# A change to a kernel

A Trainium2 kernel in Tile. Each change is traced through the code before it is run; then its result is given, and at the end why.

## The inputs

From the reference program:

~~~python
D_MODEL = 1024
BATCH = 1
SEQ = 256
DEPTH = 1
GRID_W = 64
CTX_LEN = 256
MIX_WIDTH = D_MODEL // 2
HEAD_DIM = 64
GQA_HEADS = MIX_WIDTH // HEAD_DIM
GQA_KV_HEADS = GQA_HEADS // 4
NA_HEADS = MIX_WIDTH // HEAD_DIM
NA_WIN_ROWS = 8
NA_WIN_COLS = 16
FOURIER_WIDTH = MIX_WIDTH
FOURIER_GROUPS = 4
FOURIER_GROUP_DIM = FOURIER_WIDTH // FOURIER_GROUPS
CONV_WIDTH = MIX_WIDTH
CONV_KERNEL = 31
N_BRANCHES = 4
N_EXPERTS = 16
N_EXPERT_GROUPS = 4
EXPERTS_PER_GROUP = N_EXPERTS // N_EXPERT_GROUPS
TOP_K = 2
EXPERT_FF = D_MODEL // 2
Q_BLOCK = 128
ROPE_THETA = 10000.0
EPS = 1e-6
ATTN_SCALE = HEAD_DIM ** -0.5
GQA_Q_WIDTH = GQA_HEADS * HEAD_DIM
GQA_KV_WIDTH = GQA_KV_HEADS * HEAD_DIM
NA_WIDTH = NA_HEADS * HEAD_DIM
PROJ_SIZES = (GQA_Q_WIDTH, GQA_KV_WIDTH, GQA_KV_WIDTH, NA_WIDTH, NA_WIDTH, NA_WIDTH,
              FOURIER_WIDTH, 2 * CONV_WIDTH, N_BRANCHES * D_MODEL)
PROJ_SPLITS = tuple(int(v) for v in np.cumsum(PROJ_SIZES)[:-1])
def setup_inputs(seed: int = 0) -> dict:
    key = jax.random.key(seed)
    ks = jax.random.split(key, 22)
    D = D_MODEL
    def nrm(k, shape, std):
        return jax.random.normal(k, shape, jnp.float32) * std
    return {
        "x": nrm(ks[0], (BATCH, SEQ, D), 1.0),
        "c": nrm(ks[1], (BATCH, D), 1.0),
        "ctx": nrm(ks[2], (BATCH, CTX_LEN, D), 1.0),
        "c_ctx": nrm(ks[3], (D,), 1.0),
        "w_mod": nrm(ks[4], (DEPTH, D, 6 * D), 0.5 * D ** -0.5),
        "b_mod": nrm(ks[5], (DEPTH, 6 * D), 0.02),
        "norm1_g": 1.0 + nrm(ks[6], (DEPTH, D), 0.02),
        "norm2_g": 1.0 + nrm(ks[7], (DEPTH, D), 0.02),
        "w_in": nrm(ks[8], (DEPTH, D, IN_WIDTH), D ** -0.5),
        "q_norm_g": 1.0 + nrm(ks[9], (DEPTH, HEAD_DIM), 0.02),
        "k_norm_g": 1.0 + nrm(ks[10], (DEPTH, HEAD_DIM), 0.02),
        "na_rpb": nrm(ks[11], (DEPTH, NA_HEADS, 2 * NA_WIN_ROWS - 1, 2 * NA_WIN_COLS - 1), 0.02),
        "conv_w": nrm(ks[12], (DEPTH, CONV_KERNEL, CONV_WIDTH), CONV_KERNEL ** -0.5),
        "conv_b": nrm(ks[13], (DEPTH, CONV_WIDTH), 0.01),
        "conv_norm_g": 1.0 + nrm(ks[14], (DEPTH, CONV_WIDTH), 0.02),
        "w_branch": nrm(ks[15], (DEPTH, N_BRANCHES, MIX_WIDTH, D), MIX_WIDTH ** -0.5),
        "w_out": nrm(ks[16], (DEPTH, D, D), D ** -0.5),
        "w_router": nrm(ks[17], (D, N_EXPERTS), D ** -0.5),
        "router_bias": nrm(ks[18], (N_EXPERTS,), 0.01),
        "w_expert_gu": nrm(ks[19], (DEPTH, N_EXPERTS, D, 2 * EXPERT_FF), D ** -0.5),
        "w_expert_down": nrm(ks[20], (DEPTH, N_EXPERTS, EXPERT_FF, D), EXPERT_FF ** -0.5),
        "final_norm_g": 1.0 + nrm(ks[21], (D,), 0.02),
    }
def setup_inputs(seed=0):
    import zlib
    import numpy as np
    out = dict(_drawn_inputs(seed))
    spreads = {}
    factors = {'norm1_g': 5.516,
     'q_norm_g': 5.938,
     'k_norm_g': 8.0,
     'na_rpb': 64.0,
     'conv_b': 28.343,
     'conv_norm_g': 38.879,
     'final_norm_g': 7.511,
     'norm2_g': 7.797,
     'router_bias': 3.606}
    for name, (base, spread) in spreads.items():
        noise = np.random.default_rng([zlib.crc32(name.encode()), seed]).standard_normal(out[name].shape)
        drawn = base * np.exp(spread * noise) if base else spread * noise
        out[name] = __import__('jax').numpy.asarray(drawn.astype(out[name].dtype))
    for name, factor in factors.items():
        out[name] = (out[name] * factor).astype(out[name].dtype)
    return out
~~~

## The kernel

This version passes the check below. Parts that the changes do not touch are left out, as marked.

~~~python
from contextlib import ExitStack
import numpy as np
import concourse.bass as bass
import concourse.tile as tile
from concourse import mybir
from concourse._compat import with_exitstack
F32 = mybir.dt.float32
F32R = mybir.dt.float32r
I32 = mybir.dt.int32
BF16 = mybir.dt.bfloat16
AF = mybir.ActivationFunctionType
ALU = mybir.AluOpType
AX = mybir.AxisListType
ET = mybir.EngineType
PSUM = bass.MemoryType.PSUM
P = 128
D = 1024
S = 256
NK = D // P
NT = S // P
# ... lines 21 to 25 left out
NE = 16
FF = 512
CAP = 64
# ... lines 29 to 35 left out
for _n, _w in (
    ("cc", 16), ("n1g", 8), ("n2g", 8), ("ident", 128), ("iota", CAP), ("mhalf", 2), ("slot", 4), ("rep", 128), ("blk4", 4),
    ("pow2", 48), ("bm", 48),
    ("convw", 4 * KC), ("convb", 4), ("convg", 4), ("ones", 128), ("tri", 128), ("ropec", 128), ("ropes", 128), ("qg", 64),
    ("qgs", 64), ("kg", 64), ("kgs", 64), ("wr", 128), ("rb8", 32), ("low4", 128),
):
# ... lines 42 to 47 stand in the diff
    V, SC, G, PE = nc.vector, nc.scalar, nc.gpsimd, nc.tensor
    def dump(name, ap):
        if dbg is not None and name in dbg:
            nc.gpsimd.dma_start(dbg[name], ap)
    N_W, N_H = 4, 9
    cp = ctx.enter_context(tc.tile_pool(name="cp", bufs=1))
    small = ctx.enter_context(tc.tile_pool(name="small", bufs=4))
# ... lines 55 to 62 left out
    def mm_t(name):
        return pt("mm", name)
    def sc_t(name):
        return pt("sc", name)
    def tr_t(name):
        return pt("tr", name)
# ... lines 69 to 75 left out
    ident = pks("ident")
    mhalf = pks("mhalf")
    ones = pks("ones")
    xs = cp.tile([P, NT, D], F32, name="xs")
# ... lines 80 to 86 left out
    def rstd_of(dst, ssum, n, cols):
        G.tensor_scalar(dst, ssum, 1.0 / n, EPS, op0=ALU.mult, op1=ALU.add)
        G.tensor_tensor(dst, dst, mhalf[:, 0:1].to_broadcast([P, cols]) if cols > 2 else mhalf[:, :cols], op=ALU.pow)
    rp = ctx.enter_context(tc.tile_pool(name="rp", bufs=1))
# ... lines 91 to 105 left out
    def t4(name, shape, dt=F32):
# ... lines 107 to 109 left out
    def t2(name, shape=(P, 512), dt=F32, tag="t2", bufs=7):
# ... lines 111 to 118 left out
    SC.activation(cth, cc, AF.Tanh, scale=0.5)
    csil = mp.tile([P, NK, 32], F32, name="csil")
    V.memset(csil, 0.0)
    V.scalar_tensor_tensor(cth, cth, 1.0, cc, op0=ALU.add, op1=ALU.mult)
    V.tensor_scalar_mul(csil[:, :, 0:2], cth, 0.5)
    bm = pks("bm").rearrange("p (s j b) -> p s j b", s=3, j=4)
    def mod_set(s, out):
# ... lines 126 to 134 left out
        for h in range(2):
            (V.tensor_copy if h else SC.copy)(m[:, 256 * h : 256 * h + 256], acc[:, 256 * h : 256 * h + 256])
        t = tr_t(f"mt_{s}")
        for b in range(4):
            PE.transpose(t[:, 128 * b : 128 * (b + 1)], m[:, 128 * b : 128 * (b + 1)], ident)
        mt = small.tile([P, 4, 4, 2], F32, name=f"mc_{s}", tag="mc", bufs=2)
        V.tensor_tensor(mt.rearrange("p j b r -> p b j r"), t.rearrange("p (b j r) -> p b j r", b=4, j=4)[:, :, :, 0:2],
                        bm[:, s].rearrange("p j b -> p b j").unsqueeze(3).to_broadcast([P, 4, 4, 2]), op=ALU.add)
        out.append(mt)
    def mod_sums(i, res):
        acc = mp.tile([P, D], F32, name=f"acc{i}", tag="macc", bufs=1)
        for k2 in range(NK // 2):
            wm = wp.tile([P, 2, D], F32, tag="w", name=f"wv{i}_{k2}")
            nc.sync.dma_start(wm, A["w_mod"][2 * P * k2 : 2 * P * (k2 + 1), D * i : D * (i + 1)]
                              .rearrange("(k p) n -> p k n", p=P))
            for k in (2 * k2, 2 * k2 + 1):
                for j in range(2):
                    s = slice(512 * j, 512 * j + 512)
                    if k == 0:
                        V.tensor_scalar_mul(acc[:, s], wm[:, k % 2, s], csil[:, k, 0:1])
                    else:
                        V.scalar_tensor_tensor(acc[:, s], wm[:, k % 2, s], csil[:, k, 0:1], acc[:, s],
                                               op0=ALU.mult, op1=ALU.add)
                yield
        res.append(acc)
    def mod_cols(i, dst):
        res = []
# ... lines 162 to 168 stand in the diff
        ssum = small.tile([P, NT], F32, name=f"ss{name}", tag="ss")
        for t in range(NT):
            SC.activation(xT[:, 1024 * t : 1024 * (t + 1)], src[:, t, :], AF.Square, accum_out=ssum[:, t : t + 1])
        rstd = small.tile([P, NT], F32, name=f"rs{name}", tag="rs")
        rstd_of(rstd, ssum, D, NT)
        for t in range(NT):
            V.tensor_scalar_mul(dst[:, t, :], src[:, t, :], rstd[:, t : t + 1])
        for kk in range(4):
            tp = tr_t(f"xtr{name}{kk}")
            for k2 in range(2):
                for t in range(NT):
                    PE.transpose(tp[:, 256 * k2 + 128 * t : 256 * k2 + 128 * (t + 1)],
                                 dst[:, t, (2 * kk + k2) * P : (2 * kk + k2 + 1) * P], ident)
            (SC.copy if kk % 2 else V.tensor_copy)(xT[:, 512 * kk : 512 * (kk + 1)], tp)
        return xT.rearrange("p (k t) -> p k t", k=NK)
    H = []
    def modulated(xT, r, name):
        hi = big(f"hhi{name}", F32R).rearrange("p (k t) -> p k t", k=NK)
        lo = big(f"hlo{name}", F32R).rearrange("p (k t) -> p k t", k=NK)
        for k in range(NK):
            f = xT[:, k, :]
            if k % 2 == 0:
                V.tensor_scalar(f, f, a1[:, k, r : r + 1], sh1[:, k, r : r + 1], op0=ALU.mult, op1=ALU.add)
            else:
                SC.activation(f, f, AF.Identity, scale=a1[:, k, r : r + 1], bias=sh1[:, k, r : r + 1])
# ... lines 194 to 215 left out
    def stream(src, kt, name, sub=V.tensor_tensor):
# ... lines 217 to 227 left out
    def product(src, kt, targets, name, ws=None):
# ... lines 229 to 243 left out
    def in_cols(c0, name, kind, rs=(0,), ws=None):
# ... lines 245 to 261 left out
    def rest_of_mod():
        yield from mod_cols(4, a2)
        V.scalar_tensor_tensor(a2, a2, 1.0, pks("n2g"), op0=ALU.add, op1=ALU.mult)
        yield from mod_cols(3, sh2)
        wr = pks("wr").rearrange("p (k e) -> p k e", k=NK)
        V.tensor_tensor(wr2, wr, a2.unsqueeze(2).to_broadcast([P, NK, NE]), op=ALU.mult)
# ... lines 268 to 272 left out
        res = []
# ... lines 274 to 293 left out
        V.tensor_tensor(dst, src, tmp, op=ALU.add)
# ... lines 295 to 297 left out
        V.tensor_reduce(dst, sq, axis=AX.X, op=ALU.add)
        rstd_of(dst, dst, HD, nh)
    def split(hi, lo, src, scale=None):
        if scale is None:
            SC.copy(hi, src)
            V.tensor_sub(lo, src, hi.bitcast(F32))
        else:
            SC.activation(hi, src, AF.Copy, scale=scale)
            V.scalar_tensor_tensor(lo, src, scale, hi.bitcast(F32), op0=ALU.mult, op1=ALU.subtract)
    def stacked(dst, lower, upper, eng):
        for h in range(2):
            own, other = slice(64 * h, 64 * h + 64), slice(64 - 64 * h, 128 - 64 * h)
            eng[0](dst(h)[own], lower[own])
            eng[1](dst(h)[other], upper[own])
    qG = big("qG", F32R).rearrange("p (g i q) -> p g i q", g=2, i=4)
# ... lines 313 to 317 left out
    for t in range(NT):
        qq = t2(f"qq{t}", (P, NH, HD))
        for c in range(2):
            SC.copy(qq[:, 4 * c : 4 * c + 4, :], gq[c][:, 256 * t : 256 * t + 256].rearrange("p (h d) -> p h d", h=4))
        head_rstd(qs[:, t, :], qq, NH, f"q{t}")
        G.tensor_scalar_mul(qs[:, t, :], qs[:, t, :], HD ** -0.5)
# ... lines 324 to 326 left out
        tp = tr_t(f"qtr{t}")
        for i in range(4):
            PE.transpose(tp[:, 128 * i : 128 * (i + 1)], qr[:, i].rearrange("p g d -> p (g d)"), ident)
        qhl = [t2(f"q{v}{t}", (P, 4, P), F32R, "st", 2) for v in "hl"]
        split(*qhl, tp.rearrange("p (i q) -> p i q", i=4))
# ... lines 332 to 338 stand in the diff
        for t in range(NT):
            kt = 2 * r + t
            acc = gkv[r][:, 256 * t : 256 * t + 256]
            SC.copy(vg[:, kt, :], acc[:, 128:256])
            kk = bp.tile([P, 2, HD], F32, name=f"kk{kt}", tag="kk", bufs=2)
            SC.copy(kk, acc[:, :128].rearrange("p (h d) -> p h d", h=2))
            kr = small.tile([P, 2], F32, name=f"kr{kt}", tag="kr")
            head_rstd(kr, kk, 2, f"k{kt}")
            kn = bp.tile([P, 2, HD], F32, name=f"kn{kt}", tag="kn", bufs=2)
            for h in range(2):
                V.tensor_scalar_mul(kk[:, h, :], kk[:, h, :], kr[:, h : h + 1])
            if r == 0:
                rope(kn, kk, "k", t, 2)
            else:
                V.tensor_tensor(kn, kk, pks("kg").unsqueeze(1).to_broadcast([P, 2, HD]), op=ALU.mult)
# ... lines 354 to 360 stand in the diff
    G.memset(zp[:, :, 0 : KC // 2], 0.0)
    G.memset(zp[:, :, KC // 2 + S :], 0.0)
    tb = t4("tb", (P, CT, S))
    for c in range(2):
        acc, = in_cols(3328 + 256 * c, f"cb{c}", ch_major)
        SC.activation(tb[:, 2 * c : 2 * c + 2, :], halves(acc), AF.Tanh, scale=0.5)
    cv = t4("cv", (P, CT, S))
    convw = pks("convw").rearrange("p (c k) -> p c k", c=CT)
    for c in range(2):
        acc, = in_cols(2816 + 256 * c, f"ca{c}", ch_major)
        V.scalar_tensor_tensor(zp[:, 2 * c : 2 * c + 2, KC // 2 : KC // 2 + S], tb[:, 2 * c : 2 * c + 2, :], 1.0,
                               halves(acc), op0=ALU.add, op1=ALU.mult)
    def conv_taps():
        for ct in range(CT):
            V.tensor_scalar_mul(cv[:, ct, :], zp[:, ct, 0:S], convw[:, ct, 0:1])
            for j in range(1, KC):
                V.scalar_tensor_tensor(cv[:, ct, :], zp[:, ct, j : j + S], convw[:, ct, j : j + 1], cv[:, ct, :],
                                       op0=ALU.mult, op1=ALU.add)
                yield
            V.tensor_scalar(cv[:, ct, :], cv[:, ct, :], 0.5, pks("convb")[:, ct : ct + 1], op0=ALU.mult, op1=ALU.add)
    taps = conv_taps()
    aside.append((1, 0, 4, taps))
    def attention(name, q_of, k_of, v_of, scale_of, bias, y):
        yhi, ylo = y
        for m in range(NH // 2):
# ... lines 386 to 416 left out
            for t in range(NT):
                for kt in range(4):
                    for hh in range(2):
                        PE.matmul(o[64 * hh : 64 * hh + 64, 128 * t : 128 * t + 128], v_of(2 * m + hh, kt),
                                  PTs[hh][t][:, 128 * kt : 128 * kt + 128], start=(kt == 0), stop=(kt == 3))
            split(yhi[:, m, :], ylo[:, m, :], o[:, :S])
# ... lines 423 to 426 left out
    for c in range(2):
        accs = in_cols(1280 + 256 * c, f"nk{c}", ch_major, (0, 1))
        for r in range(2):
            m, s = slice(2 * c, 2 * c + 2), slice(256 * r, 256 * r + 256)
            khl = [t2(f"nk{v}{c}{r}", (P, 2, S), F32R, "st", 2) for v in "hl"]
            split(*khl, halves(accs[r]))
            stacked(lambda h: kTn[h][:, m, s], *khl, (SC.copy, SC.copy))
    vn = big("vn").rearrange("p (k c) -> p k c", k=4)
    for c in range(2):
        accs = in_cols(1792 + 256 * c, f"nv{c}", tok_major, (0, 1))
        for r in range(2):
            SC.copy(vn[:, 2 * r : 2 * r + 2, 256 * c : 256 * c + 256], halves(accs[r]))
    def half(h, i):
# ... lines 440 to 447 stand in the diff
    qN = big("qN", F32R).rearrange("p (h m q) -> p h m q", h=2, m=4)
    qNl = t4("qNl", (P, 4, S), F32R)
    for c in range(2):
        acc, = in_cols(768 + 256 * c, f"nq{c}", ch_major)
        m = slice(2 * c, 2 * c + 2)
        qh = t2(f"nqh{c}", (P, 2, S), F32R, "st", 2)
        split(qh, qNl[:, m, :], halves(acc), HD ** -0.5)
        stacked(lambda h: qN[:, h, m, :], qh, qh, (SC.copy, SC.copy))
    uf = t4("uf", (P, NT, MIX))
    for c in range(2):
        acc, = in_cols(2304 + 256 * c, f"fu{c}", tok_major)
        SC.copy(uf[:, :, 256 * c : 256 * c + 256], halves(acc))
    y1 = new_y(1)
    attention("n",
              lambda h, t, i: (qNl[half(h % 2, 1)] if i else qN[:, h % 2])[:, h // 2, 128 * t : 128 * t + 128],
              lambda h, i: kTn[h % 2][half(h % 2, i), h // 2, :],
              lambda h, kt: vn[:, kt, 64 * h : 64 * h + 64],
# ... lines 465 to 490 left out
    def conv_post():
# ... lines 492 to 498 left out
        for t in range(NT):
            for ct in range(CT):
                PE.matmul(ss[:, 2 * t : 2 * t + 2], sq[:, 256 * ct + 128 * t : 256 * ct + 128 * t + 128],
                          ones[:, 0:2], start=(ct == 0), stop=(ct == CT - 1))
        rs = small.tile([P, NT], F32, name="crs", tag="rs")
        V.tensor_copy(rs, ss[:, 0:4].rearrange("p (t r) -> p t r", r=2)[:, :, 0])
        rstd_of(rs, rs, MIX, NT)
        bc = tr_t("cbc")
        for t in range(NT):
            PE.matmul(bc[:, 128 * t : 128 * t + 128], rs[:, t : t + 1].to_broadcast([P, P]), ident,
                      start=True, stop=True)
        hg = small.tile([P, CT], F32, name="chg", tag="chg", bufs=1)
        G.tensor_scalar_mul(hg, pks("convg"), 0.5)
        V.tensor_tensor(cv, cv, bc[:, :S].unsqueeze(1).to_broadcast([P, CT, S]), op=ALU.mult)
        for ct in range(CT):
            SC.activation(th[:, ct, :], cv[:, ct, :], AF.Tanh, scale=hg[:, ct : ct + 1])
            V.scalar_tensor_tensor(cv[:, ct, :], th[:, ct, :], 1.0, cv[:, ct, :], op0=ALU.add, op1=ALU.mult)
            split(y[0][:, ct, :], y[1][:, ct, :], cv[:, ct, :], hg[:, ct : ct + 1])
        dump("y3", y[0].bitcast(F32))
        return y
    units = "hhhh22222hhhwwww"
    pools = dict(h=(hp, "h"), w=(wp, "w"))
    n_units = [0]
    W = {}
# ... lines 523 to 529 stand in the diff
            pair, r = divmod(n_units[0], 12)
            pool, tag = pools[units[n_units[0] % len(units)]]
            n_units[0] += 1
            e, q = 2 * pair + r % 2, r // 2
# ... lines 534 to 538 left out
    for n, get in ((0, lambda: y0), (1, lambda: y1), (2, fourier), (3, conv_post)):
        if n == 2:
            g1row = big("g1row")
            nc.gpsimd.dma_start(g1row[:, :D], A["b_mod"][2 * D : 3 * D].unsqueeze(0).to_broadcast([P, D]))
# ... lines 543 to 547 left out
        for half in range(2):
            gts = []
            for c in range(2):
                acc, = in_cols(3840 + 1024 * n + 512 * half + 256 * c, f"gl{n}{half}{c}", ch_major)
                gt = gp.tile([P, 512], F32, name=f"gt{n}{half}{c}", tag="gt")
                SC.activation(gt, acc, AF.Tanh, scale=0.5)
# ... lines 554 to 558 left out
            for c in range(2):
                k0 = 4 * half + 2 * c
# ... lines 561 to 563 left out
                else:
                    V.scalar_tensor_tensor(gts[c], gts[c], 1.0, zs[c], op0=ALU.add, op1=ALU.mult)
                    G.tensor_tensor(mt, mt, gts[c], op=ALU.add)
# ... lines 567 to 572 left out
    for k in range(NK):
        split(mh[:, k, :], ml[:, k, :], merged[:, k, :], 0.5)
    for j in range(2):
        t = tr_t(f"g1r{j}")
        PE.matmul(t, ones, g1acc[0][:, 512 * j : 512 * (j + 1)], start=True, stop=True)
        V.tensor_tensor(g1row[:, 512 * j : 512 * (j + 1)], g1row[:, 512 * j : 512 * (j + 1)], t, op=ALU.add)
    lg = [pt("md", "logits0"), sc_t("logits1")]
    ssp = small.tile([P, NT, 4], F32, name="ssp", tag="ssp", bufs=1)
    for c in range(4):
# ... lines 582 to 584 left out
        cs = slice(256 * c, 256 * c + 256)
        for t in range(NT):
            xc = xs[:, t, cs]
            tmp = gp.tile([P, 512], F32, name=f"xo{c}{t}", tag="gt")
            V.tensor_tensor(tmp[:, :256], accs[t][:, :256], g1row[:, cs], op=ALU.mult)
# ... lines 590 to 596 stand in the diff
                kk = 2 * c + k
                PE.matmul(lg[t][:, :NE], tmp[:, 256 + 128 * k : 256 + 128 * (k + 1)], wr2[:, kk, :],
                          start=(kk == 0), stop=(kk == NK - 1))
    dump("x2", xs)
# ... lines 601 to 603 left out
    V.tensor_reduce(rstd, ssp, axis=AX.X, op=ALU.add)
    rstd_of(rstd, rstd, D, NT)
    scr = rp.tile([P, NT, NE], F32, name="scr")
    for t in range(NT):
        V.scalar_tensor_tensor(scr[:, t, :], lg[t][:, :NE], rstd[:, t : t + 1], crow, op0=ALU.mult, op1=ALU.add)
    last_exp = SC.activation(scr, scr, AF.Exp, scale=-1.0)
    V.tensor_scalar(scr, scr, 1.0, None, op0=ALU.add)
# ... lines 611 to 614 left out
    V.tensor_tensor(sel2, scr.rearrange("p t (g i) -> p (t g) i", g=NG).unsqueeze(2).to_broadcast([P, N8, 2, 4]),
                    pks("rb8").rearrange("p (n i) -> p n i", i=4).unsqueeze(2).to_broadcast([P, N8, 2, 4]), op=ALU.add)
# ... lines 617 to 620 left out
    def scr_t(*shape):
# ... lines 622 to 631 left out
        V.tensor_tensor(gt, vj, vi, op=ALU.is_gt)
        V.tensor_tensor(eq, vj, vi, op=ALU.is_equal)
        gf, ef = (v.rearrange("p n i j -> p (n i j)") for v in (gt, eq))
        V.tensor_tensor(ef, ef, low4[:, : 16 * n], op=ALU.mult)
        V.tensor_tensor(gf, gf, ef, op=ALU.add)
        rk = rp.tile([P, n, 4], F32, name=f"rk_{name}")
        V.tensor_reduce(rk, gt, axis=AX.X, op=ALU.add)
        return rk
    two = scr_t(N8, 2, 4)
    flat = sel2.rearrange("p n r i -> p n (r i)")
    for d in range(2):
        V.tensor_tensor(two[:, :, d, :], sel, flat[:, :, d + 1 : d + 5], op=ALU.add)
    gsum = rp.tile([P, N8], F32, name="gsum")
    V.tensor_reduce(gsum, two.rearrange("p n d i -> p n (d i)"), axis=AX.X, op=ALU.max)
# ... lines 646 to 650 left out
    last_route = V.scalar_tensor_tensor(mask, rk, 1.5, gsel.unsqueeze(2).to_broadcast([P, N8, 4]),
                                        op0=ALU.is_lt, op1=ALU.mult)
    maskv = mask.rearrange("p (t g) i -> p t (g i)", t=NT)
    cum = tr_t("cum")
    for t in range(NT):
        for t2_ in range(t + 1):
            PE.matmul(cum[:, NE * t : NE * t + NE], tri16 if t2_ == t else ones16, maskv[:, t2_, :],
                      start=(t2_ == 0), stop=(t2_ == t))
    for t in range(NT):
        PE.matmul(cum[:, NE * NT : NE * NT + NE], ones16, maskv[:, t, :], start=(t == 0), stop=(t == NT - 1))
    key = rp.tile([P, NT, NE], F32, name="key")
    V.tensor_tensor(key, cum[:, : NT * NE].rearrange("p (t e) -> p t e", t=NT), maskv, op=ALU.mult)
    key16 = rp.tile([P, NT, NE], BF16, name="key16")
    G.tensor_copy(key16, key)
    cntf = rp.tile([P, NE], F32, name="cntf")
    V.tensor_copy(cntf, cum[:, NT * NE : NT * NE + NE])
# ... lines 667 to 681 stand in the diff
    set_banks(ctx, "psB", gu=2, y=2, sc=2, tr=2)
    iota = pks("iota")
    def mm(*a, **k):
        tc.keep_in_program_order(PE.matmul(*a, **k))
    def tr(*a):
        tc.keep_in_program_order(PE.transpose(*a))
    ep = ctx.enter_context(tc.tile_pool(name="ep", bufs=2, reuse_waits="tile"))
    zero16 = rp.tile([P, 2], BF16, name="zero16")
    G.memset(zero16, 0.0)
    rep4 = rp.tile([P, P], F32R, name="rep4")
    G.tensor_copy(rep4, pks("rep"))
    last_oh = []
    def onehot(name, cols, first, tag, bufs):
        res = []
        for t in range(NT):
            kv = cols(t)
            ne = kv.shape[-1]
            oh = ep.tile([P, 4 if tag == "oh" else 1, CAP], F32R, name=f"oh{name}{t}", tag=f"{tag}{t}", bufs=bufs)[:, :ne, :]
            if first == 0:
                last_oh[:] = [V.tensor_tensor(oh, iota.unsqueeze(1).to_broadcast([P, ne, CAP]),
                                              kv.unsqueeze(2).to_broadcast([P, ne, CAP]), op=ALU.is_equal)]
            else:
                for c in range(ne):
                    V.scalar_tensor_tensor(oh[:, c, :], iota, float(first + CAP * c), kv[:, c : c + 1].to_broadcast([P, CAP]),
                                           op0=ALU.add, op1=ALU.is_equal)
            res.append(oh.rearrange("p e s -> p (e s)"))
        return res
    def modulated2(dst, src, k):
        if k % 2:
            SC.activation(dst, src, AF.Identity, scale=a2[:, k : k + 1], bias=sh2[:, k : k + 1])
        else:
            V.tensor_scalar(dst, src, a2[:, k : k + 1], sh2[:, k : k + 1], op0=ALU.mult, op1=ALU.add)
    def gather_step(hg, oh, k, name):
        n = oh[0].shape[-1]
        g = (sc_t if k % 2 else tr_t)(f"ga{name}{k}")[:, :n]
# ... lines 717 to 723 stand in the diff
        for k in ks:
            for e, (gu, slots) in enumerate(members):
                wv = gu[k].rearrange("p (a j n) -> p a j n", a=2, j=2)
                for p in range(2):
                    r = 64 * p + 32 * e
                    mm(acc[r : r + 32, :].rearrange("p (a n) -> p a n", a=2), slots(k), wv[:, :, p, :],
                       start=(k == 0), stop=(k == NK - 1))
            beside(k)
    def hidden(si, acc):
        n = si.shape[-1]
        SC.activation(si, acc[:, :n], AF.Silu)
# ... lines 735 to 741 stand in the diff
                for p in range(2):
                    r = 64 * (f // 2) + 32 * e
                    d = 64 * p + 32 * e
                    h = p ^ flip
                    mm(y[d : d + 32, :], hT[:, f % 2, r : r + 32], dn[f][:, 512 * h : 512 * h + 512], start=(f == 0), stop=(f == 3))
    def gated(ys, y, gsl, flip, yh, yl):
        V.scalar_tensor_tensor(ys, y, gsl, G2[flip], op0=ALU.mult, op1=ALU.mult)
        for p in range(2):
            r = slice(64 * p, 64 * p + 64)
            split(yh[r, p ^ flip, :], yl[r, p ^ flip, :], ys[r, :])
    def scatter(name, t, j, parts):
        o = sc_t(f"sc{name}{t}{j}")
        for i, (a, b) in enumerate(parts):
            mm(o, a[:, 128 * t : 128 * t + 128], b, start=(i == 0), stop=(i == len(parts) - 1))
        ao = xs[:, t, 512 * j : 512 * j + 512]
        V.tensor_tensor(ao, ao, o, op=ALU.add)
    def places(name, lhs):
        tp = tr_t(f"ot{name}")[:, :S]
        for t in range(NT):
            mm(tp[:, 128 * t : 128 * t + 128], lhs(t), ident16, start=True, stop=True)
        return tp
    def compared(tp, c, name, tag="oTv", bufs=1):
        ohT = ep.tile([P, S], F32R, name=f"oT{name}", tag=tag, bufs=bufs)
        V.tensor_scalar(ohT, tp, pks("slot")[:, c : c + 1], None, op0=ALU.is_equal)
# ... lines 766 to 778 left out
        tp = tr_t(f"gs{pair}")
# ... lines 780 to 791 left out
    def key_rows(pair):
        kr = ep.tile([P, NT, 2, 2, SB], BF16, name=f"kr{pair}", tag="kr", bufs=1)
        for t in range(NT):
            G.tensor_copy(kr[:, t], key16[:, t, 2 * pair : 2 * pair + 2].unsqueeze(1).unsqueeze(3).to_broadcast([P, 2, 2, SB]))
        return kr
    def more_gather(e):
        oh = onehot(f"v{e}", lambda t: key[:, t, e : e + 1], CAP, "ohv", 1)
        rows = ep.tile([P, 2, 512], F32, name=f"rw{e}", tag="ys", bufs=1)
        for h in range(2):
            g = sc_t(f"gav{e}{h}")
            i = 0
            for t in range(NT):
                for src in (xh, xl):
                    mm(g[:CAP, :], oh[t], src[:, t, 512 * h : 512 * h + 512], start=(i == 0), stop=(i == 2 * NT - 1))
                    i += 1
            (V.tensor_copy if h else SC.copy)(rows[:CAP, h, :], g[:CAP, :])
        tp = tr_t(f"gsv{e}")
        for p in range(2):
            for t in range(NT):
                mm(tp[64 * p : 64 * p + 64, 0:2], oh[t].bitcast(F32), gate[:, t, e : e + 1].to_broadcast([P, 2]),
                   start=(t == 0), stop=(t == NT - 1))
        gsl = ep.tile([P, 1], F32, name=f"gslv{e}", tag="gslv", bufs=4)
        V.tensor_copy(gsl, tp[:, 0:1])
        hg = ep.tile([P, NK, CAP], F32, name=f"hgv{e}", tag="hgv", bufs=2)
# ... lines 816 to 822 stand in the diff
    def more_up(e, hg):
        acc = pt("y", f"guv{e}")
        for k in range(NK):
            wv = W[e][0][k].rearrange("p (a j n) -> p a j n", a=2, j=2)
            for p in range(2):
                mm(acc[64 * p : 64 * p + 64, :].rearrange("p (a n) -> p a n", a=2), hg[:, k, :], wv[:, :, p, :],
                   start=(k == 0), stop=(k == NK - 1))
        si = ep.tile([P, 256], F32, name=f"siv{e}", tag="siv", bufs=2)
        hidden(si, acc)
        return si
    def more_down(e, gsl, si):
        tp = tr_t(f"htv{e}")
        turn_hidden(tp, si)
        hT = ep.tile([P, 2, 128], F32, name=f"hTv{e}", tag="hTv", bufs=1)
        V.tensor_copy(hT.rearrange("p c s -> p (c s)"), tp[:, :256])
        ohT = compared(places(f"v{e}", lambda t: key16[:, t, e : e + 1].to_broadcast([P, P])), 2, f"v{e}")
        y = pt("gu", f"yv{e}")
        for f in range(4):
            r = 64 * (f // 2)
            for p in range(2):
                mm(y[64 * p : 64 * p + 64, :], hT[:, f % 2, r : r + 64], W[e][1][f][:, 512 * p : 512 * p + 512],
                   start=(f == 0), stop=(f == 3))
        ys = ep.tile([P, 2, 512], F32, name=f"ysv{e}", tag="ys", bufs=1)[:, 0, :]
        Y = [ep.tile([P, 512], F32R, name=f"y{n}v{e}", tag=f"y{n}v", bufs=1) for n in "hl"]
        for c in range(2):
            s = slice(256 * c, 256 * c + 256)
            V.scalar_tensor_tensor(ys[:, s], y[:, s], gsl, G2[0][:, s], op0=ALU.mult, op1=ALU.mult)
            split(Y[0][:, s], Y[1][:, s], ys[:, s])
        for t in range(NT):
            for j in range(2):
                r = slice(64 * j, 64 * j + 64)
                scatter(f"v{e}", t, j, [(ohT[r], v[r]) for v in Y])
    def rest(e):
# ... lines 856 to 858 left out
        oh = []
        for t in range(NT):
            o = ep.tile([P, 4 * CAP], F32R, name=f"ohr{e}{t}", tag=f"oh{t}", bufs=1)[:, :P]
            for c in range(2):
                V.scalar_tensor_tensor(o[:, CAP * c : CAP * c + CAP], iota, float(2 * CAP + CAP * c),
                                       key[:, t, e : e + 1].to_broadcast([P, CAP]), op0=ALU.add, op1=ALU.is_equal)
            oh.append(o)
        hg = ep.tile([P, NK, P], F32, name=f"hgr{e}", tag="hg", bufs=2)
        for k in range(NK):
            gather_step(lambda k: hg[:, k, :], oh, k, f"r{e}")
        tp = tr_t(f"gsr{e}")
        for t in range(NT):
            mm(tp[:, 0:2], oh[t].bitcast(F32), gate[:, t, e : e + 1].to_broadcast([P, 2]), start=(t == 0), stop=(t == NT - 1))
        gsl = ep.tile([P, 1], F32, name=f"gslr{e}", tag="gslv", bufs=4)
        V.tensor_copy(gsl, tp[:, 0:1])
        acc = [pt("gu", f"gur{e}{a}") for a in range(2)]
        for k in range(NK):
            for a in range(2):
                mm(acc[a], hg[:, k, :], gu[k][:, 512 * a : 512 * a + 512], start=(k == 0), stop=(k == NK - 1))
        si = ep.tile([P, 512], F32, name=f"sir{e}", tag="si", bufs=1)
        SC.activation(si, acc[0], AF.Silu)
# ... lines 880 to 886 stand in the diff
        ys = [pt("y", f"yr{e}{h}") for h in range(2)]
        for f in range(4):
            for h in range(2):
                mm(ys[h], hT[:, 128 * f : 128 * f + 128], dn[f][:, 512 * h : 512 * h + 512], start=(f == 0), stop=(f == 3))
        for h in range(2):
            s = ep.tile([P, 2, 512], F32, name=f"ysr{e}{h}", tag="ys", bufs=1)[:, 0, :]
            for p in range(2):
                r = slice(64 * p, 64 * p + 64)
                V.scalar_tensor_tensor(s[r], ys[h][r], gsl[r], G2[p ^ h][r], op0=ALU.mult, op1=ALU.mult)
            Y = [ep.tile([P, 512], F32R, name=f"y{n}r{e}{h}", tag=f"y{n}v", bufs=1) for n in "hl"]
            split(*Y, s)
            for t in range(NT):
                scatter(f"r{e}{h}", t, h, [(ohT, v) for v in Y])
    def hint(label, cond):
        for eng in (ET.PE, ET.DVE, ET.Activation):
            traced = nc.cur_bb.bb.instructions
            n, before = len(traced), next(x for x in reversed(traced) if x.engine == eng)
            tc.mark_branch_hint_location(label, cond, engines=[eng])
            for x in nc.cur_bb.bb.instructions[n:]:
                tc.add_manual_dep(x, before.name, mybir.DependencyInfo(mybir.DependencyClass.NoSync, mybir.DependencyReason.DATA),
                                  reason="hint")
    new_group(0)
    after_oh = last_oh[0]
    n_first = 2
# ... lines 911 to 917 stand in the diff
    engs = [ET.PE, ET.DVE, ET.Activation]
    load_units(24 - n_units[0])
    top = 2 ** 16 - 1
    def flags_and_gates():
# ... lines 922 to 924 left out
        V.tensor_scalar(fl[:, 8:16], fl[:, 0:8], float(CAP), None, op0=ALU.is_gt)
        V.tensor_scalar(fl[:, 0:8], fl[:, 0:8], float(SB), None, op0=ALU.is_gt)
        V.tensor_scalar(fl[:, 16:32], cntf, float(CAP), None, op0=ALU.is_gt)
        V.tensor_scalar(fl[:, 32:48], cntf, float(2 * CAP), None, op0=ALU.is_gt)
        V.tensor_tensor(fl, fl, pks("pow2"), op=ALU.mult)
        fsum = rp.tile([P, 3], F32, name="fsum")
        V.tensor_reduce(fsum, fl.rearrange("p (w b) -> p w b", w=3), axis=AX.X, op=ALU.add)
        flags = rp.tile([P, 3], I32, name="flags")
        V.tensor_copy(flags, fsum)
        gate = rp.tile([P, NT, NE], F32, name="gate")
        V.tensor_tensor(gate, maskv, scr, op=ALU.mult)
        gs = rp.tile([P, NT], F32, name="gs")
        V.tensor_reduce(gs, gate, axis=AX.X, op=ALU.add)
        V.reciprocal(gs, gs)
        V.tensor_tensor(gate, gate, gs.unsqueeze(2).to_broadcast([P, NT, NE]), op=ALU.mult)
        dump("gate", gate)
        gate2 = rp.tile([P, NT, NE, 2], F32R, name="gate2")
        split(gate2[:, :, :, 0], gate2[:, :, :, 1], gate)
# ... lines 943 to 953 stand in the diff
                scatter(f"e{pair}", t, j, [(ohTs[pair][j], v[:, j, :]) for v in Ys[pair]])
    bits = {}
    def first_steps(k):
        nonlocal_flags(k)
# ... lines 958 to 961 left out
    def nonlocal_flags(k):
        if k == 4:
            bits["fg"] = flags_and_gates()
        if k == 6:
            f = bits["fg"][0]
            bits["fpe"] = nc.values_load(f[0:1, 0:1], engines=[ET.PE], min_val=0, max_val=top)
            bits["fpair"] = nc.values_load(f[0:1, 0:1], engines=engs, min_val=0, max_val=top)
            bits["fmore"] = nc.values_load(f[0:1, 1:2], engines=engs, min_val=0, max_val=top)
    for pair in range(NPAIR):
        if 0 < pair < NPAIR - 1:
            load_units(12)
        blocks = [pt("gu", f"gu{pair}{b}") for b in range(2)]
        mm(blocks[1], zero16[:, 0:1].to_broadcast([P, P]), zero16[:, 0:1].to_broadcast([P, 512]), start=True, stop=True)
        beside = first_steps if pair == 0 else (lambda k: None)
        up_steps(blocks[0], members(pair, 0), range(NK), beside)
# ... lines 977 to 992 stand in the diff
        gate_rows(pair, *gp_)
        tp = tr_t(f"ht{pair}")
        for b in range(2):
            turn_hidden(tp[:, 256 * b : 256 * b + 256], si[:, b, :])
        hT = ep.tile([P, 2, 2, 128], F32, name=f"hT{pair}", tag="hT", bufs=1)
        SC.copy(hT.rearrange("p b c s -> p (b c s)"), tp)
        kr = key_rows(pair)
        tp = places(f"e{pair}", lambda t: kr[:, t].rearrange("p q e s -> p (q e s)"))
        ohTs[pair] = [compared(tp, c, f"e{pair}{c}", "oT", 2) for c in range(2)]
        if pair % 2 and pair + 1 < NPAIR:
# ... lines 1003 to 1010 stand in the diff
        ys_ = [pt("y", f"y{pair}{b}") for b in range(2)]
        mm(ys_[1], zero16[:, 0:1].to_broadcast([P, P]), zero16[:, 0:1].to_broadcast([P, 512]), start=True, stop=True)
        dns = [W[2 * pair + e][1] for e in range(2)]
# ... lines 1014 to 1043 stand in the diff
    col = (t % GRID_W).astype(np.float32)
    n = HD // 4
    inv = (np.float32(10000.0) ** (-np.arange(n, dtype=np.float32) / np.float32(n))).astype(np.float32)
    ang = np.concatenate([row[:, None] * inv, col[:, None] * inv], axis=-1).astype(np.float32)
    c, s = np.cos(ang), np.sin(ang)
    cc = np.repeat(c, 2, axis=1)
    ss = np.stack([-s, s], axis=-1).reshape(S, HD)
    return cc.astype(np.float32), ss.astype(np.float32)
def _dft_tables():
# ... lines 1053 to 1057 left out
    sn[:, HS - 1] = 0.0
    cl = np.concatenate([np.cos(a)[:, :HS], sn], axis=1) / np.sqrt(S)
    cl = cl.reshape(NT, P, 2 * HS).transpose(1, 0, 2).reshape(P, -1)
    cd = np.concatenate([np.cos(b), -np.sin(b)], axis=1) / np.sqrt(P)
# ... lines 1062 to 1067 stand in the diff
    swap = lambda v: v.reshape(-1, 2)[:, ::-1].reshape(-1)
    cc, ss = _rope_tables()
    tab = lambda v: v.reshape(NT, P, HD).transpose(1, 0, 2).reshape(P, -1)
# ... lines 1071 to 1085 stand in the diff
        & (np.arange(P)[:, None] // CAP == np.arange(P)[None, :] // SB % 2),
        blk4=np.arange(P)[:, None] // SB == np.arange(4)[None, :], pow2=rows(2.0 ** np.concatenate([np.arange(16), np.arange(16), np.arange(16)])),
    )
    pk = np.empty((P, PKW), np.float32)
# ... lines 1090 to 1100 left out
    return dict(
        pk=pk, b_mod=f["b_mod"][0], x=f["x"][0], ctx=f["ctx"][0], w_mod=f["w_mod"][0], w_in=f["w_in"][0],
        dft=_dft_tables(), bias=bias, w_branch=f["w_branch"][0], w_out=f["w_out"][0],
        w_gu=f["w_expert_gu"][0], w_down=f["w_expert_down"][0], fng=f["final_norm_g"],
# ... lines 1105 to 1119 left out
~~~

## The check

Each version is built for the chip and then run in the instruction-level simulator with its race detector on. The run must end, and the outputs must be finite and agree with the reference within bounds. A version can fail by a data race, a semaphore race, a deadlock, NaN or inf, wrong values, a read of memory that it has not written, or a refusal by the build. The simulator fills memory that was never written with NaN and refuses most reads of bytes that still belong to an earlier tile. Tile gives a tile its slot at its first write; tiles of one tag take their slots in the order in which the code first writes them, while other ready work may be reordered; a deadlock over slots is found when the kernel is built.

## Change 1, to the kernel above

~~~diff
--- before.py
+++ after.py
@@ -42,6 +42,8 @@
     _PK[_n] = (_off, _w)
     _off += _w
 PKW = _off
+def chan(k):
+    return slice(2 * P * (k // 2) + k % 2, 2 * P * (k // 2 + 1), 2)
 @with_exitstack
 def mixer_moe(ctx: ExitStack, tc: tile.TileContext, A, out, dbg=None):
     nc = tc.nc
@@ -162,7 +164,7 @@
         yield from mod_sums(i, res)
         t = pt("md", f"mt_{i}")
         for b in range(NK):
-            PE.matmul(t[:, 2 * b : 2 * b + 2], res[0][:, P * b : P * (b + 1)], ones[:, 0:2], start=True, stop=True)
+            PE.matmul(t[:, 2 * b : 2 * b + 2], res[0][:, chan(b)], ones[:, 0:2], start=True, stop=True)
         V.tensor_tensor(dst, t[:, : 2 * NK].rearrange("p (b r) -> p b r", r=2)[:, :, 0],
                         pks("bm")[:, NK * i : NK * (i + 1)], op=ALU.add)
     def turned_norm(src, dst, xT, name):
@@ -332,7 +334,10 @@
         stacked(lambda g: qG[:, g, :, 128 * t : 128 * (t + 1)], *qhl, (SC.copy, SC.copy))
     kG = big("kG", F32R)
     kT = kG[:, :1024].rearrange("p (g k n) -> p g k n", g=2, k=4)
-    kTl = kG[:, 1024:1536].rearrange("p (k n) -> p k n", k=4)
+    kTl = kG[:, 1024:2048].rearrange("p (g k n) -> p g k n", g=2, k=4)
+    for g in range(2):
+        hs = slice(64 - 64 * g, 128 - 64 * g)
+        SC.activation(kTl[hs, g], ident[hs].unsqueeze(1).to_broadcast([64, 4, P]), AF.Copy, scale=0.0)
     vg = bp.tile([P, 4, P], F32, name="vg")
     gkv = in_cols(512, "gkv", tok_major, (0, 1))
     for r in range(2):
@@ -354,7 +359,10 @@
             tp = tr_t(f"ktr{kt}")
             PE.transpose(tp[:, :P], kn.rearrange("p h d -> p (h d)"), ident)
             kh = bp.tile([P, P], F32R, name=f"kh{kt}", tag="kh", bufs=2)
-            split(kh, kTl[:, kt, :], tp[:, :P])
+            SC.copy(kh, tp[:, :P])
+            for g in range(2):
+                hs = slice(64 * g, 64 * g + 64)
+                V.tensor_sub(kTl[hs, g, kt], tp[hs, :P], kh[hs].bitcast(F32))
             stacked(lambda g: kT[:, g, kt, :], kh, kh, (SC.copy, SC.copy))
     CT = 4
     zp = t4("zp", (P, CT, S + KC - 1))
@@ -440,8 +448,8 @@
         return slice(64 * h, 64 * h + 64) if i else slice(0, P)
     y0 = new_y(0)
     attention("g",
-              lambda h, t, i: qG[half(h // 4, i), h // 4, h % 4, 128 * t : 128 * t + 128],
-              lambda h, i: (kTl[half(h // 4, 1)] if i else kT[:, h // 4]).rearrange("p k n -> p (k n)"),
+              lambda h, t, i: qG[:, h // 4, h % 4, 128 * t : 128 * t + 128],
+              lambda h, i: (kTl if i else kT)[:, h // 4].rearrange("p k n -> p (k n)"),
               lambda h, kt: vg[:, kt, 64 * (h // 4) : 64 * (h // 4) + 64],
               lambda h, t: qs[:, t, h : h + 1], None, y0)
     dump("y0", y0[0].bitcast(F32))
@@ -523,7 +531,7 @@
     def load_unit(e, q, pool, tag):
         t = pool.tile([P, 2, 1024], F32, name=f"we{e}_{q}", tag=tag)
         src = A["w_gu"][e, 256 * q : 256 * (q + 1), :] if q < 4 else A["w_down"][e, 256 * (q - 4) : 256 * (q - 3), :]
-        nc.sync.dma_start(t, src.rearrange("(k p) n -> p k n", p=P))
+        nc.sync.dma_start(t, src.rearrange("(p k) n -> p k n", k=2))
         return [t[:, 0, :], t[:, 1, :]]
     def load_units(n):
         for _ in range(n):
@@ -590,7 +598,7 @@
             V.tensor_tensor(xc, xc, tmp[:, :256], op=ALU.add)
             tp = tr_t(f"x2tr{c}{t}")
             for k in range(2):
-                PE.transpose(tp[:, 128 * k : 128 * (k + 1)], xs[:, t, P * (2 * c + k) : P * (2 * c + k + 1)], ident)
+                PE.transpose(tp[:, 128 * k : 128 * (k + 1)], xs[:, t, chan(2 * c + k)], ident)
             SC.copy(tmp[:, 256:], tp[:, :256])
             SC.activation(tmp[:, :256], xc, AF.Square, accum_out=ssp[:, t, c : c + 1])
             for k in range(2):
@@ -667,15 +675,15 @@
     with tc.issue_after(last_exp.ins if hasattr(last_exp, "ins") else last_exp):
         for t in range(NT):
             last_xh = SC.activation(xh[:, t, :], xs[:, t, :], AF.Copy, scale=rstd[:, t : t + 1])
-    def low_rows(k0, k1):
-        s = slice(P * k0, P * k1)
+    def low_rows(k):
+        s = chan(k)
         for t in range(NT):
             V.scalar_tensor_tensor(xl[:, t, s], xs[:, t, s], rstd[:, t : t + 1], xh[:, t, s].bitcast(F32),
                                    op0=ALU.mult, op1=ALU.subtract)
     with tc.issue_after(last_xh.ins if hasattr(last_xh, "ins") else last_xh):
         SC.activation(rp.tile([P, 1], F32, name="warm"), mhalf[:, 0:1], AF.Silu)
     with tc.issue_after(last_route.ins if hasattr(last_route, "ins") else last_route):
-        low_rows(0, 1)
+        low_rows(0)
     dump("key", key)
     load_units(max(0, N_W2 + 6 - n_units[0]))
     phase_a.close()
@@ -717,7 +725,7 @@
         i = 0
         for t in range(NT):
             for src in (xh, xl):
-                mm(g, src[:, t, P * k : P * (k + 1)], oh[t], start=(i == 0), stop=(i == 2 * NT - 1))
+                mm(g, src[:, t, chan(k)], oh[t], start=(i == 0), stop=(i == 2 * NT - 1))
                 i += 1
         modulated2(hg(k), g, k)
     def up_steps(acc, members, ks, beside=lambda k: None):
@@ -735,7 +743,7 @@
         V.tensor_tensor(si, si, acc[:, n:], op=ALU.mult)
     def turn_hidden(tp, si):
         for c in range(2):
-            tr(tp[:, 128 * c : 128 * c + 128], si[:, 128 * c : 128 * c + 128], ident)
+            tr(tp[:, 128 * c : 128 * c + 128], si[:, c::2], ident)
     def down(y, hT, dns, flip):
         for f in range(4):
             for e, dn in enumerate(dns):
@@ -816,7 +824,7 @@
         tp = tr_t(f"gtv{e}")
         for k in range(NK):
             d = tp[:, CAP * k : CAP * (k + 1)]
-            tr(d, rows[:CAP, k // 4, P * (k % 4) : P * (k % 4 + 1)], ident[:CAP, :CAP])
+            tr(d, rows.rearrange("p h n -> p (h n)")[:CAP, chan(k)], ident[:CAP, :CAP])
         for k in range(NK):
             modulated2(hg[:, k, :], tp[:, CAP * k : CAP * (k + 1)], k)
         return hg, gsl
@@ -880,7 +888,7 @@
         V.tensor_tensor(si, si, acc[1], op=ALU.mult)
         tp = tr_t(f"htr{e}")
         for f in range(4):
-            tr(tp[:, 128 * f : 128 * f + 128], si[:, 128 * f : 128 * f + 128], ident)
+            tr(tp[:, 128 * f : 128 * f + 128], si[:, chan(f)], ident)
         hT = ep.tile([P, 512], F32, name=f"hTr{e}", tag="hT", bufs=1)
         V.tensor_copy(hT, tp)
         ohT = compared(places(f"r{e}", lambda t: key16[:, t, e : e + 1].to_broadcast([P, P])), 3, f"r{e}")
@@ -911,7 +919,7 @@
     def first_gather(k):
         if k:
             with tc.issue_after(after_oh.ins if hasattr(after_oh, "ins") else after_oh):
-                low_rows(k, k + 1)
+                low_rows(k)
         group_step(0, k)
     for k in range(n_first):
         first_gather(k)
@@ -943,11 +951,31 @@
         return flags, gate, gate2
     NPAIR = NE // 2
     rows_of, si_of = {}, {}
-    def more_of(pair, f):
+    def if_more(bit, f):
+        with tc.If((fmore & (1 << bit)) > 0):
+            f(bit)
+    def of(pair):
+        return (2 * pair, 2 * pair + 1)
+    def rows_for(e):
+        rows_of[e] = more_gather(e)
+    def up_for(e):
+        si_of[e] = more_up(e, rows_of[e][0])
+    def more_first():
+        with tc.If((fpair & (1 << 8)) > 0):
+            for e in of(0):
+                if_more(e, lambda e: (rows_for(e), up_for(e)))
+    def more_ups(pair):
         with tc.If((fpair & (1 << (8 + pair))) > 0):
-            for e in (2 * pair, 2 * pair + 1):
-                with tc.If((fmore & (1 << e)) > 0):
-                    f(e)
+            for e in of(pair):
+                if_more(e, up_for)
+    def more_rest(pair):
+        two = pair + 1 < NPAIR
+        with tc.If((fpair & ((3 if two else 1) << (8 + pair))) > 0):
+            for e in of(pair):
+                if_more(e, lambda e: more_down(e, rows_of[e][1], si_of[e]))
+            if two:
+                for e in of(pair + 1):
+                    if_more(e, rows_for)
     def scatter_pair(pair):
         for t in range(NT):
             for j in range(2):
@@ -977,16 +1005,16 @@
         flags, gate, gate2 = bits["fg"]
         fpe, fpair, fmore = (bits[n] for n in ("fpe", "fpair", "fmore"))
         if pair == NPAIR - 2:
-            frest = nc.values_load(flags[0:1, 2:3], engines=engs + [ET.SP], min_val=0, max_val=top)
+            others = [ET.DVE, ET.Activation, ET.Pool, ET.SP]
+            frest = nc.values_load(flags[0:1, 2:3], engines=[ET.PE] + others, min_val=0, max_val=top)
+            fnone = nc.values_load(flags[0:1, 2:3], engines=others, min_val=0, max_val=top)
         both = (fpe & (1 << pair)) > 0
         with tc.If(both):
             up_steps(blocks[1], members(pair, 1), range(NK))
         si = ep.tile([P, 2, 256], F32, name=f"si{pair}", tag="si", bufs=1)
         for b in range(2):
             hidden(si[:, b, :], blocks[b])
-        if pair == 0:
-            more_of(0, lambda e: rows_of.__setitem__(e, more_gather(e)))
-        more_of(pair, lambda e: si_of.__setitem__(e, more_up(e, rows_of[e][0])))
+        more_ups(pair) if pair else more_first()
         gp_ = gate_pair(pair)
         if pair:
             scatter_pair(pair - 1)
@@ -1003,8 +1031,6 @@
             new_group(pair // 2 + 1)
             for k in range(NK):
                 group_step(pair // 2 + 1, k)
-        if pair + 1 < NPAIR:
-            more_of(pair + 1, lambda e: rows_of.__setitem__(e, more_gather(e)))
         if pair == NPAIR - 2:
             fng = pk[:, _PK["convw"][0] : _PK["convw"][0] + D]
             nc.sync.dma_start(fng, A["fng"].unsqueeze(0).to_broadcast([P, D]))
@@ -1014,30 +1040,34 @@
         down(ys_[0], hT[:, 0], dns, 0)
         with tc.If(both):
             down(ys_[1], hT[:, 1], dns, 1)
-        more_of(pair, lambda e: more_down(e, rows_of[e][1], si_of[e]))
+        more_rest(pair)
         Ys[pair] = [ep.tile([P, 2, 512], F32R, name=f"y{n}{pair}", tag=f"y{n}", bufs=1) for n in "hl"]
         ys = ep.tile([P, 2, 512], F32, name=f"ys{pair}", tag="ys", bufs=1)
         for b in range(2):
             gated(ys[:, b, :], ys_[b], gates_[pair][:, b : b + 1], b, *Ys[pair])
     hint("rest", frest > 0)
     scatter_pair(NPAIR - 1)
+    fss = small.tile([P, NT, 4], F32, name="fss", tag="fss", bufs=1)
+    def final_norm():
+        junk = ep.tile([P, 2, 512], F32, name="junk", tag="ys", bufs=1)
+        for t in range(NT):
+            for h in range(2):
+                SC.activation(junk[:, h, :], xs[:, t, 512 * h : 512 * h + 512], AF.Square,
+                              accum_out=fss[:, t, h : h + 1])
+            fr = fss[:, t, 2:3]
+            G.tensor_tensor(fr, fss[:, t, 0:1], fss[:, t, 1:2], op=ALU.add)
+            rstd_of(fr, fr, D, 1)
+            for h in range(2):
+                s = slice(512 * h, 512 * h + 512)
+                V.scalar_tensor_tensor(xs[:, t, s], xs[:, t, s], fr, fng[:, s], op0=ALU.mult, op1=ALU.mult)
+                (nc.sync if h else nc.scalar).dma_start(out[128 * t : 128 * t + 128, s], xs[:, t, s])
+    with tc.If(fnone < 1):
+        final_norm()
     with tc.If(frest > 0, label="rest"):
         for e in range(NE):
             with tc.If((frest & (1 << e)) > 0):
                 rest(e)
-    junk = ep.tile([P, 2, 512], F32, name="junk", tag="ys", bufs=1)
-    fss = small.tile([P, NT, 2], F32, name="fss", tag="fss", bufs=1)
-    for t in range(NT):
-        for h in range(2):
-            SC.activation(junk[:, h, :], xs[:, t, 512 * h : 512 * h + 512], AF.Square,
-                          accum_out=fss[:, t, h : h + 1])
-        fr = small.tile([P, 2], F32, name=f"fr{t}", tag="rs")
-        G.tensor_tensor(fr[:, 0:1], fss[:, t, 0:1], fss[:, t, 1:2], op=ALU.add)
-        rstd_of(fr[:, 0:1], fr[:, 0:1], D, 1)
-        for h in range(2):
-            s = slice(512 * h, 512 * h + 512)
-            V.scalar_tensor_tensor(xs[:, t, s], xs[:, t, s], fr[:, 0:1], fng[:, s], op0=ALU.mult, op1=ALU.mult)
-            (nc.sync if h else nc.scalar).dma_start(out[128 * t : 128 * t + 128, s], xs[:, t, s])
+        final_norm()
 def _rope_tables():
     t = np.arange(S)
     row = (t // GRID_W).astype(np.float32)
@@ -1062,6 +1092,9 @@
     return np.concatenate([cl, cd], axis=1).astype(np.float32)
 def _cols(v):
     return np.asarray(v).reshape(-1, P).T
+def _pairs(v):
+    v = np.asarray(v).reshape(-1, P, 2, *np.asarray(v).shape[1:])
+    return np.moveaxis(v, 1, 0).reshape(P, -1)
 def layout(i):
     f = {k: np.asarray(v) for k, v in i.items()}
     rows = lambda v: np.broadcast_to(np.asarray(v)[None, :], (P, v.shape[0]))
@@ -1071,15 +1104,15 @@
     qg, kg = f["q_norm_g"][0], f["k_norm_g"][0]
     parts = dict(
         cc=np.stack([_cols(f["c"][0]), _cols(f["c_ctx"])], axis=2).reshape(P, -1),
-        n1g=_cols(f["norm1_g"][0]), n2g=_cols(f["norm2_g"][0]),
+        n1g=_cols(f["norm1_g"][0]), n2g=_pairs(f["norm2_g"][0]),
         ident=np.eye(P), convw=f["conv_w"][0].T.reshape(4, P, KC).transpose(1, 0, 2).reshape(P, -1),
         convb=_cols(f["conv_b"][0]), convg=_cols(f["conv_norm_g"][0]),
         ones=np.ones((P, P)), tri=np.triu(np.ones((P, P))),
         iota=rows(np.arange(1, CAP + 1)), ropec=tab(cc), ropes=tab(ss),
         qg=rows(qg), qgs=rows(swap(qg)), kg=rows(kg), kgs=rows(swap(kg)),
-        wr=f["w_router"].reshape(NK, P, NE).transpose(1, 0, 2).reshape(P, -1), rb8=rows(np.tile(f["router_bias"], NT)),
+        wr=_pairs(f["w_router"]), rb8=rows(np.tile(f["router_bias"], NT)),
         low4=rows(np.tile(np.tril(np.ones((4, 4)), -1).reshape(-1), 8)), mhalf=np.full((P, 2), -0.5),
-        bm=_cols(f["b_mod"][0]),
+        bm=np.concatenate([(_pairs if s in (3, 4) else _cols)(f["b_mod"][0][D * s : D * (s + 1)]) for s in range(6)], axis=1),
         slot=np.stack([32 * (np.arange(P) // 64) + np.arange(P) % 32 + 1, 32 * (1 - np.arange(P) // 64) + np.arange(P) % 32 + 1,
                        np.arange(P) % CAP + CAP + 1, np.arange(P) + 2 * CAP + 1], axis=1),
         rep=(np.arange(P)[:, None] % SB == np.arange(P)[None, :] % SB)
~~~

### Trace

1. Hunks in order.
 - `chan(k)`: slice from 256*(k//2)+k%2 to 256*(k//2+1), step 2.
 - `mod_cols`: stationary operand becomes `res[0][:, chan(b)]`.
 - `kG`: `kTl` grows from columns 1024:1536 to 1024:2048, shape [P,2,4,128], with half of it zeroed by ScalarE.
 - Key loop: `split` becomes a copy to `kh` plus two `tensor_sub`.
 - Attention "g": low-part operands now use all partitions.
 - `load_unit`: rows grouped "(p k)".
 - `x2tr`, `low_rows`, `gather_step`, `turn_hidden`, `more_gather`, `rest`: strided channel slices.
 - `more_of` becomes `more_first`, `more_ups`, `more_rest`.
 - `frest` gains Pool, and `fnone` is new.
 - Final norm moves into two `If` bodies; `fss` becomes [P,NT,4].
 - Host: `_pairs` for `n2g`, `wr` and sections 3 and 4 of `bm`.

2. Slice bounds. `chan(0)` is 0,2,..,254; `chan(1)` is 1,3,..,255; `chan(4)` is 512,..,766; `chan(7)` is 769,..,1023. Each has 128 elements and none passes 1024.

3. Do weight rows match gathered channels? `src.rearrange("(p k) n -> p k n", k=2)` puts row 256q+2p+k in partition p, block k. `gu[k]` at k=5 comes from q=2, block 1, so partition p holds row 512+2p+1. `gather_step` puts `src[:, t, chan(5)]`, channel 513+2p, on output partition p. These agree, and k=0 and k=7 follow the same formula.

4. Modulation constants. `_pairs` reshapes 1024 values to (4,128,2) and moves the 128 axis first, so column 2q+j of row p is v[256q+2p+j], which is `chan`. For `w_router` it gives (128,4,2,16), read as "(k e)". `mod_cols(4, a2)` and `mod_cols(3, sh2)` emit `chan(b)` sums and add sections 3 and 4 of `bm`, the two that were permuted. Sections 0 to 2 and 5 keep `_cols`; `mod_set` views all of `bm` as three sets of 16, so set 0 is exactly sections 0 and 1, matching first-norm data still in `_cols` order. The shared-shift router row is in lines left out. It sees `wr` and `sh2` in one common order.

5. Router product. `xs[:, t, chan(2*c+k)]` for c=3, k=1 is 769..1023, inside the chunk 768:1024 that `xc` has just updated. It meets `wr2[:, 7, :]`, whose rows are 769+2p. Order and readiness both hold.

6. Does `low_rows` still cover each read? `low_rows(0)` writes even columns of 0:256. `first_gather(1)` calls `low_rows(1)` before `group_step(0,1)`, which reads `chan(1)`. Eight calls partition all 1024 columns; `more_gather` reads contiguous blocks only in `more_first`, after `up_steps` has run its beside steps. The body of `first_steps` is partly left out, but the k-th gather consumes only the k-th slice.

7. Down side. Rows 64p.. of the up product hold hidden channels 256p+n. `si[:, c::2]` transposes n=2i+c onto partition i. `dn[f]` holds row 256*(f//2)+2i+f%2, and `down` takes `hT[:, f % 2, r..]` with r from f//2. For f=3 both are 257+2i. `more_down` has the same indexing. In `rest`, `si[:, chan(3)]` is 257..511 in steps of 2 and meets `dn[3]`. In `more_gather`, the flattened rows with `chan(k)` give [64,128], transposed to [128,64]. All agree.

8. Key storage. The `big` tiles are viewed elsewhere as 8*256=2048 columns (`hhi`), so 1024:2048 fits. The zero write for g=0 covers partitions 64:128, for g=1 0:64; the subtract writes 0:64 for g=0 and 64:128 for g=1. Together all 128 partitions of both g and all four kt are written before `attention("g")`. `ident` is finite, so scale 0.0 gives zero.

9. Does the full contraction give the right score? `stacked` puts q-high on own partitions and q-low on the others. With `kTl` zero on the others, the second matmul is q-high times k-low plus finite times zero, equal to the former half contraction. The subtract takes one PSUM input and one SBUF input, starting in equal quadrants, and writes SBUF, which VectorE may do.

10. Could the earlier first write of `kG` wait on itself? The write now precedes the `gkv` products. `qG` precedes it still, so order within that tag stays as coded unless an unseen line in `in_cols` takes a `big` tile. The modulated inputs are read by later `in_cols` calls too, so the `gkv` call cannot have been what freed them. No cycle appears.

11. Conditional flow. Pair 0: gather(0), up(0), gather(1), up(1). At pair 3, `more_ups(3)` reads `hgv` of 6 and 7; `more_rest(3)` tests 3<<11, bits 11 and 12, runs down for 6 and 7, then gathers 8 and 9. Pair 6 tests bits 14 and 15; pair 7 tests bit 15 alone. Inner tests use the same `fmore` bit for producer and consumer, so no skipped gather is read.

12. Slots for that order. `hgv` has 2, and both were read in `more_ups` before the next gathers. `siv` has 2, consumed by `more_down` before the next ups. `gslv` has 4. `ys` has 1: each `ysv` and `rows` is finished before `ys{pair}` is written. In PSUM, `ys_` holds both "y" banks during `more_rest`, but that body takes only "gu", "sc" and "tr", and `hidden` has already read the "gu" blocks. `more_up` takes "y" before `ys_` exists. No wait is circular.

13. Registers. `final_norm` uses ScalarE, Pool, VectorE, the sync queue and the scalar queue. `fnone` is loaded on DVE, Activation, Pool and SP; `frest` adds PE. No engine in either body lacks its condition.

14. Are the two final norms exclusive and ordered? `fnone < 1` and `frest > 0` read the same nonnegative word, so exactly one body runs and `xs` is scaled once. `fss` columns 0 and 1 are written before Pool sums them into column 2; column 3 is never read. The removed `fr` tile leaves no reader. Tile tracks `xs`, `junk`, `fss` and `out` through both blocks, and `scatter_pair(7)` precedes them.

15. Strided operands. Fp32 step 2 starts on 4-byte multiples. The Trainium skill's PSUM page warns that non-contiguous patterns slow matmuls. Whether the float32r stationary operand has a stricter stride rule, the Trainium skill does not say; the step is a plain element step within a partition, which an operand pattern encodes.

16. Weighing. No wrong index or missing writer was found. The riskiest new access is the full-partition read of `kTl`, closed by the zeroing activation on the opposite half. Remaining doubt lies in the twice-traced final norm inside `If` and in the strided float32r operand. The forecast is a pass.

Verdict before the run: it passes the check (chance of passing: 83 in 100).

### Result

The version passed the check. It also gave the right result on a Trainium2 chip.

## Why change 1 passed

A near version deadlocked:

~~~text
DeadlockException: Deadlock detected!
Tile ysr00_8786 (needed by I-8660, BassTileConditionalBlock from kernel.py::1068) is waiting for a slot of tag 'ys' of pool 'ep' (bufs=1); all of that tag's slots are held by junk_8638.
If the tiles on a line above must be live at the same time, raise bufs= for their tag or give some of them another tag.
  line 1149, in kernel: with tile.TileContext(nc) as tc:
~~~

From that version to this one:

~~~diff
--- before.py
+++ after.py
@@ -1048,7 +1048,7 @@
     hint("rest", frest > 0)
     scatter_pair(NPAIR - 1)
-    junk = ep.tile([P, 2, 512], F32, name="junk", tag="ys", bufs=1)
     fss = small.tile([P, NT, 4], F32, name="fss", tag="fss", bufs=1)
     def final_norm():
+        junk = ep.tile([P, 2, 512], F32, name="junk", tag="ys", bufs=1)
         for t in range(NT):
             for h in range(2):
~~~

The most fragile place was the single slot of tag "ys" in pool "ep" around the twice-traced final norm. `final_norm()` is traced first under `tc.If(fnone < 1)`, then `rest(e)` is traced, whose `ysr{e}{h}` tiles take the same tag with `bufs=1`, then `final_norm()` again. At run time only one norm executes, but Tile allocates for the whole traced program.

Here `junk = ep.tile(... tag="ys", bufs=1)` stands inside `final_norm`. The first junk's last accessor lies in the first conditional block, so its slot can pass to `ysr00`; a second junk takes it after the `rest(e)` blocks, still inside `tc.If(frest > 0, label="rest")`.

The near version made one junk outside the function. Its first write was in the early block and its last use in the norm after `rest`, so it held the slot across the `rest(e)` blocks. Such a block needed the slot, and junk's last use came after it. The message says this: `ysr00_8786`, needed by a `BassTileConditionalBlock`, waits while the slots are held by `junk_8638`. Moving that allocation is the only difference. The original kernel had one junk too, but used it only after `rest`.

The rule, that a slot stays held until every accessor is done, comes from Tile's release behaviour and is confirmed by the message. The near version never became a program for a chip.

The trace in hindsight. Step 6 is false where it says that `more_gather` reads only in `more_first`: `more_rest` calls it too, through `rows_for`. Those calls come later still, when all eight slices are written, so the step's conclusion stands. The index steps 2 to 9 and the exclusivity of the two norms in step 14 carried the forecast, but the place most at risk was not closed. Step 12 examined "ys" only for `ysv`, `rows` and `ys{pair}`; step 14 listed junk as tracked data and never asked how long it keeps the slot across `rest`. Step 16 only named the twice-traced norm as a doubt. The passes in the simulator and on the chip settle, for this kernel, the stride-2 float32r operands of step 15, and that doubt only for the branch that these inputs ran. Steps 4, 6 and 10 rested partly on left-out lines: the router row and uses of `mod_set`, the body of `first_steps`, and `in_cols`.

To carry over. When a helper is traced twice with other users of a one-slot tag in between, check that its scratch tile is allocated inside the helper, since one shared tile keeps the slot from its first write in the first trace to its last use in the second, even if only one branch runs.
